# A change to a kernel

A Trainium2 kernel in raw Bass. Each change is traced through the code before it is run; then its result is given, and at the end why.

## The inputs

From the reference program:

~~~python
D_MODEL = 1024
BATCH = 1
SEQ = 512
DEPTH = 2
GRID_W = 64
D_MIX = D_MODEL
ATTN_WIDTH = D_MIX // 2
SSD_WIDTH = D_MIX - ATTN_WIDTH
HEAD_DIM = 64
N_Q_HEADS = ATTN_WIDTH // HEAD_DIM
N_KV_HEADS = 2
KV_WIDTH = N_KV_HEADS * HEAD_DIM
Q_BLOCK = 128
ROPE_THETA = 10000.0
ROPE_AXIS_DIM = HEAD_DIM // 2
SSD_HEAD_DIM = 64
SSD_HEADS = SSD_WIDTH // SSD_HEAD_DIM
SSD_GROUPS = 2
D_STATE = 128
D_CONV = 5
CONV_PAD = D_CONV // 2
CHUNK = 128
CONV_CH = SSD_WIDTH + 2 * SSD_GROUPS * D_STATE
DT_MIN = 0.001
DT_MAX = 0.1
D_IN_PROJ = ATTN_WIDTH + 2 * KV_WIDTH + SSD_WIDTH + CONV_CH + 2 * SSD_HEADS
D_FF = -(-8 * D_MODEL // (3 * 256)) * 256
EPS = 1e-6
CTX_LEN = 256
RMS_EPS = 1e-6
N_MOD = 6
SHORT_W = 3
HY_WIDTH = 512
HY_EMB = 33
HY_FF = 64
HY_FAST = 0.3
HY_SLOW = 1.5
HY_TARGET = 1e-2
HY_SHIFT = 0.05
ML_HEADS = 4
ML_HEAD_DIM = 128
ML_WIDTH = ML_HEADS * ML_HEAD_DIM
ML_CHUNK = 64
IN0_COLS = 3 * HY_WIDTH + 4 * ML_WIDTH + 4 * ML_HEADS
MLA_HEADS = 8
MLA_NOPE = 128
def setup_inputs(seed=0):
    out = dict(first_inputs(seed))
    for name, value in second_inputs(seed + 1).items():
        if name != "x":
            out[name + "_2"] = value
    return out
def setup_inputs(seed=0):
    import zlib
    import numpy as np
    out = dict(_drawn_inputs(seed))
    spreads = {}
    factors = {'q_norm_w': 8.0,
     'k_norm_w': 8.0,
     'conv_b': 3.528,
     'ssd_norm_w': 3.073,
     'norm_ffn_w': 3.036,
     'final_norm_w': 2.734,
     'ctx_2': 2.999,
     'ada_b_0_2': 2.719,
     'norm_mix_0_2': 8.0,
     'norm_ffn_0_2': 31.701,
     'hy_conv_b_2': 8.0,
     'hy_fb1_2': 8.0,
     'hy_fb2_2': 8.0,
     'hy_freq_2': 8.0,
     'ml_norm_g_2': 200.0,
     'ffn_conv_b_0_2': 49.492,
     'ada_b_1_2': 3.098,
     'norm_mix_1_2': 38.583,
     'norm_ffn_1_2': 48.178,
     'mla_q_norm_2': 47.778,
     'mla_kv_norm_2': 59.402,
     'ffn_conv_b_1_2': 64.0,
     'final_norm_2': 24.664,
     'ml_conv_w_2': 8.0,
     'ml_gate_b_2': 3.432}
    for name, (base, spread) in spreads.items():
        noise = np.random.default_rng([zlib.crc32(name.encode()), seed]).standard_normal(out[name].shape)
        drawn = base * np.exp(spread * noise) if base else spread * noise
        out[name] = jnp.asarray(drawn.astype(out[name].dtype))
    for name, factor in factors.items():
        out[name] = (out[name] * factor).astype(out[name].dtype)
    return out
~~~

## The kernel

This version passes the check below. Parts that the changes do not touch are left out, as marked.

~~~python
from contextlib import ExitStack, contextmanager
from itertools import count
import numpy as np
import concourse.bass as bass
from concourse import mybir
F32 = mybir.dt.float32
F32R = mybir.dt.float32r
ALU = mybir.AluOpType
ACT = mybir.ActivationFunctionType
AX = mybir.AxisListType
P = 128
D = 1024
KT = D // P
CTX, SEQ = 256, 512
TOK = CTX + SEQ
# ... lines 16 to 45 left out
class Ring:
# ... lines 47 to 56 left out
    def cols(self, n):
        return self.tiles[n].shape[-1]
# ... lines 59 to 76 left out
    def products(self, pe, n, outs, pairs, before=None):
# ... lines 78 to 89 left out
class Modulation:
    def __init__(self, nc, ctx, weights, out, place):
        self.w, self.out, self.tiles = weights, out, weights.shape[0]
# ... lines 93 to 98 left out
        self.ready = ctx.enter_context(nc.semaphore("conditions_ready", num=108))
# ... lines 100 to 108 left out
    def compute(self, dve):
# ... lines 110 to 113 left out
        if a < self.tiles:
# ... lines 115 to 117 left out
            dve.tensor_tensor_reduce(out=self.prod[:], in0=self.tile[:, a % 2], in1=self.cond[:, 0], scale=1.0,
                                     scalar=0.0, op0=ALU.mult, op1=ALU.add, accum_out=self.out[:, a, 0:1])
            dve.tensor_tensor_reduce(out=self.tile[:, a % 2], in0=self.tile[:, a % 2], in1=self.cond[:, 1], scale=1.0,
                                     scalar=0.0, op0=ALU.mult, op1=ALU.add,
                                     accum_out=self.out[:, a, 1:2]).then_inc(self.used, 1)
class ShiftRows:
    FIRST = 5
    COUNTS = ["row_spread", "row_copied", "up_rows_even", "up_rows_odd", "up_rows_used"]
    def __init__(self, Z, weights, shift, place):
        self.Z, self.w, self.shift, self.n = Z, weights, shift, weights.shape[0]
# ... lines 128 to 140 left out
    def compute(self, dve):
        a, self.computed = self.computed, self.computed + 1
        if 0 <= a < self.n:
# ... lines 144 to 146 left out
            dve.tensor_tensor_reduce(out=self.prod[:], in0=self.tile[:, a % 2], in1=self.row[:], scale=1.0, scalar=0.0,
                                     op0=ALU.mult, op1=ALU.add, accum_out=self.cols[:, a:a + 1]).then_inc(used, 1)
# ... lines 149 to 165 left out
class Form:
    def __init__(self, segs, cuts, base):
        self.segs, self.cuts, self.base = segs, cuts, base
# ... lines 169 to 185 left out
class Line:
# ... lines 187 to 193 left out
    def take(self, name, n):
        base = self.counts[name]
        self.counts[name] += n
        return base
# ... lines 198 to 207 left out
    def buffer(self, name, shape, offset, dtype=F32):
        return self.nc.alloc_sbuf_tensor_at(unique(name), shape, dtype, offset=self.place + offset)
    def slot(self, t, a, w):
        return self.banks[:, 2 * (t % 3):2 * (t % 3) + 2].rearrange("p b c -> p (b c)")[:, a:a + w]
    def outs(self, t, form, extra=0):
        wide = [w + extra * (n == len(form.cuts) - 1) for n, (_, w) in enumerate(form.cuts)]
        return [self.slot(t, form.base + a, w) for (a, _), w in zip(form.cuts, wide)]
# ... lines 215 to 254 left out
        self.Z, self.segs, self.after = Z, segs, after
# ... lines 256 to 260 left out
        self.before = 0
    def use(self, tiles):
        self.before = tiles
    def sums(self, pe):
        Z, S = self.Z, self.Z.K["squares"][:, self.span]
# ... lines 266 to 319 left out
class Enter(Stage):
# ... lines 321 to 327 left out
        Z, H, S = self.Z, self.H, self.Z.K["squares"]
# ... lines 329 to 339 left out
    def vector(self, dve):
        Z, H, S = self.Z, self.H, self.Z.K["squares"][:, self.span]
        for k in range(KT):
# ... lines 343 to 349 left out
            if k:
# ... lines 351 to 353 left out
                dve.tensor_tensor(S, S, self.sq[:, k % 2, self.span], ALU.add).then_inc(Z.sums_added, 1)
class Residual(Stage):
# ... lines 356 to 359 left out
        self.scaled, self.H, self.squares, self.after, self.kept, self.ada = scaled, H, squares, after, kept, ada
# ... lines 361 to 421 left out
    def vector(self, dve):
        Z, H = self.Z, self.H
        def follow(j):
# ... lines 425 to 430 left out
            if self.squares and j:
# ... lines 432 to 435 left out
                dve.tensor_tensor(S, S, self.sq[:, j % 2], ALU.add).then_inc(Z.sums_added, 1)
# ... lines 437 to 440 left out
        for j in range(self.n):
            t = self.t0 + j
            dve.wait_ge(Z.R.product, self.first + j + 1)
            for p, (a, w) in enumerate(self.segs):
                ps, x = Z.slot(t, self.form.base + self.form.at[p], w), self.x[:, j, a:a + w]
# ... lines 446 to 449 left out
                elif self.gate is None:
                    last = dve.tensor_tensor(x, ps, x, ALU.add)
                else:
                    last = dve.scalar_tensor_tensor(x, ps, self.gate(j, p), x, ALU.mult, ALU.add)
            last.then_inc(Z.evacuated, 1)
            Z.R.rest(dve, self.first + j + 2)
            if self.scaled:
                dve.wait_ge(Z.evacuated, t + 1)
                dve.tensor_tensor(self.x[:, j, self.span], self.x[:, j, self.span], self.tmp[:, j % 2, self.span],
                                  ALU.add).then_inc(Z.x_ready, 1)
# ... lines 460 to 466 left out
class Up(Stage):
# ... lines 468 to 539 left out
    def vector(self, dve):
# ... lines 541 to 571 left out
        def convolved(i):
# ... lines 573 to 576 left out
            base = self.H.form.base
            shifts = base + self.total
# ... lines 579 to 587 left out
            for p, (at, w) in enumerate(self.H.padded):
                last = dve.tensor_tensor(self.A[:, at:at + w], Z.slot(t, base + pieces[p][0], w), scale(p), ALU.mult)
# ... lines 590 to 598 left out
            dve.tensor_scalar(o, self.raw[:, lo:lo + span], taps[:, f, 1:2], bias[:, f, 0:1],
                              ALU.mult, ALU.add).then_inc(Z.conv_step, 1)
            dve.wait_ge(Z.conv_step, self.step0 + 2 * i + 1)
            dve.scalar_tensor_tensor(o, self.raw[:, lo - 1:lo - 1 + span], taps[:, f, 0:1], o,
                                     ALU.mult, ALU.add).then_inc(Z.conv_step, 1)
            dve.wait_ge(Z.conv_step, self.step0 + 2 * i + 2)
            dve.scalar_tensor_tensor(o, self.raw[:, lo + 1:lo + 1 + span], taps[:, f, 2:3], o,
                                     ALU.mult, ALU.add).then_inc(Z.conv_ready, 1)
# ... lines 607 to 611 left out
            last = dve.tensor_tensor(h[:, 0:self.total], Z.slot(t + 1, base, self.total),
# ... lines 613 to 618 left out
            for p, (at, w) in enumerate(self.H.padded):
                v, place = self.H.v[p], pieces[p][0]
                last = dve.scalar_tensor_tensor(h[:, place:place + w], h[:, place:place + w],
                                                self.rows.cols[:, 2 * f + 1:2 * f + 2] if self.rows
                                                else Z.slot(t + 1, shifts + v, 1),
                                                self.A[:, at:at + w], ALU.add, ALU.mult)
# ... lines 625 to 641 left out
class Shifted(Stage):
# ... lines 643 to 718 left out
    def vector(self, dve):
# ... lines 720 to 722 left out
        base = H.form.base
        shifts = base + H.form.total
        dve.memset(self.raw[:], 0.0).then_inc(Z.pads_zero, 1)
        self.norm.invert(dve)
        for j, (_, _, conv, _) in enumerate(self.kinds):
# ... lines 728 to 735 left out
            for p, (at, w) in enumerate(H.padded):
                a = H.tokens[p][0]
                last = dve.tensor_tensor(self.A[:, j % 2, at:at + w], Z.slot(t, base + H.pieces[p][0], w), K["rstd"][:, a:a + w],
# ... lines 739 to 751 left out
            dve.tensor_scalar(o, raw[:, lo:lo + span], self.taps[:, conv, 1:2], self.bias[:, conv, 0:1],
                              ALU.mult, ALU.add).then_inc(Z.conv_step, 1)
            dve.wait_ge(Z.conv_step, self.step0 + 2 * m + 1)
            dve.scalar_tensor_tensor(o, raw[:, lo - 1:lo - 1 + span], self.taps[:, conv, 0:1], o,
                                     ALU.mult, ALU.add).then_inc(Z.conv_step, 1)
            dve.wait_ge(Z.conv_step, self.step0 + 2 * m + 2)
            dve.scalar_tensor_tensor(o, raw[:, lo + 1:lo + 1 + span], self.taps[:, conv, 2:3], o,
                                     ALU.mult, ALU.add).then_inc(Z.conv_ready, 1)
# ... lines 760 to 785 left out
        self.after = after
# ... lines 787 to 789 left out
        self.before = tiles
# ... lines 791 to 885 left out
class Plain(Stage):
    def __init__(self, Z, tiles, rhs, form, high, low, rest=None, paired=None, also=None, after=None, home=None):
        self.also, self.after, self.home = also, after, home
# ... lines 889 to 895 left out
    def product(self, j):
        return self.Z.slot(self.t0 + j, self.form.base, self.form.total)
# ... lines 898 to 1026 left out
        self.Z, self.w, self.high, self.low, self.source, self.after = Z, w, high, low, source, after
# ... lines 1028 to 1030 left out
class Values(Stage):
# ... lines 1032 to 1084 left out
    def vector(self, dve):
# ... lines 1086 to 1097 left out
        for n, x in enumerate(self.tiles):
# ... lines 1099 to 1103 left out
            dve.tensor_tensor(x, x, self.turned, ALU.add).then_inc(on["rope_turned"], 1)
# ... lines 1105 to 1232 left out
class FirstMix(Stage):
# ... lines 1234 to 1243 left out
    def __init__(self, Z, c, layer, H, norm, h_base):
# ... lines 1245 to 1250 left out
        def buf(name, shape, dtype=F32, offset=None):
            size = int(np.prod(shape[1:])) * ROW
# ... lines 1253 to 1255 left out
            b = Z.buffer(name, shape, offset, dtype)
# ... lines 1257 to 1269 left out
        self.S = buf("states", [P, 2, 3, SEQ])
# ... lines 1271 to 1391 left out
    def tiles_vector(self, dve):
# ... lines 1393 to 1399 left out
        for j, name in enumerate(IN_TILES):
# ... lines 1401 to 1422 left out
            if 0 <= m < 8:
# ... lines 1424 to 1426 left out
                for q in range(1, 5):
                    if q > 1:
                        self.wait(dve, "tap", 3 * m + q - 1)
                    dve.scalar_tensor_tensor(o, self.raw[:, m % 2, q:q + SEQ], taps[:, m, q:q + 1], o, ALU.mult,
                                             ALU.add).then_inc(on["tap"] if q < 4 else on["conv_done"], 1)
# ... lines 1432 to 1504 left out
    def rope_vector(self, dve):
# ... lines 1506 to 1524 left out
        for d in range(2):
            last = dve.tensor_tensor(self.sel[:, 8 * d:8 * d + 8], ident[:, 32 * d:32 * d + 8],
                                     ident[:, 64 + 32 * d:72 + 32 * d], ALU.add)
# ... lines 1528 to 1531 left out
        for i in range(5):
# ... lines 1533 to 1554 left out
            dve.tensor_tensor(t2, x, t2, ALU.add).then_inc(on["roped"], 1)
# ... lines 1556 to 1911 left out
    def ssd_vector(self, dve):
# ... lines 1913 to 1919 left out
        step.step(dve.tensor_tensor(self.dt[:], raw, bias, ALU.add))
# ... lines 1921 to 1923 left out
        step.step(dve.scalar_tensor_tensor(self.dt[:], self.dt[:], 0.0, self.dta[:], ALU.max, ALU.add))
# ... lines 1925 to 1944 left out
        for i in range(2, 6):
# ... lines 1946 to 1950 left out
            dve.tensor_tensor(at, at, self.bank(BANK_AUX), ALU.add).then_inc(on["aux_free"], 1)
        def diag(h):
# ... lines 1953 to 1956 left out
            dve.tensor_tensor(self.Dg[:, h % 2], Z.banks[:, 0:2].rearrange("p d (t c) -> p d t c", t=LT),
                              self.mc[:, h % 2], ALU.add).then_inc(on["diag"], 1)
# ... lines 1959 to 1962 left out
        def skip(h):
# ... lines 1964 to 1966 left out
            dve.scalar_tensor_tensor(x, x, c("d_skip", self.layer)[r:r + 64, n:n + 1], self.bank(BANK_AUX)[r:r + 64],
                                     ALU.mult, ALU.add).then_inc(on["skipped"], 1)
# ... lines 1969 to 2001 left out
    def ssd_pool(self, pool):
# ... lines 2003 to 2024 left out
        def masked(h):
# ... lines 2026 to 2028 left out
            pool.tensor_tensor(self.mc[:, h % 2], masks, by, ALU.add).then_inc(on["masked"], 1)
# ... lines 2030 to 2053 left out
class Gates:
    AT = 16
    COUNTS = ["gates_in", "gates_step", "gates_abs", "gates_exp", "gates_log", "gate_rows", "gate_cols", "gate_cols_copied"]
    def __init__(self, Z, X):
        self.Z, self.G = Z, X[:, 4]
# ... lines 2059 to 2092 left out
    def vector(self, dve, j):
        Z, on = self.Z, self.Z.mix
        if j == self.AT + 1:
# ... lines 2096 to 2098 left out
            self.chain.step(dve.tensor_copy(self.t, self.G[64:128]))
            dve.scalar_tensor_tensor(self.u, self.t, -1.0, self.t, ALU.mult, ALU.max).then_inc(on["gates_abs"], 1)
        if j == self.AT + 2:
            dve.wait_ge(on["gates_log"], 1)
            self.chain.step(dve.scalar_tensor_tensor(self.t, self.t, 0.0, self.u, ALU.min, ALU.subtract))
            self.scans(dve, self.b, self.one, self.t, ALU.mult, ALU.add)
        if j == self.AT + 3:
            self.chain.step(dve.tensor_tensor(self.a, self.G[0:64], self.b, ALU.subtract))
            self.scans(dve, self.M, self.a, self.a, ALU.max, ALU.max)
        if j == self.AT + 4:
            self.chain.step(dve.tensor_tensor(self.em, self.M, self.b, ALU.add))
# ... lines 2110 to 2114 left out
class Cells(Stage):
# ... lines 2116 to 2124 left out
    def __init__(self, Z, c, gates, project, hy, qk, og, X, dram):
# ... lines 2126 to 2130 left out
        def buf(name, shape, dtype=F32):
            b = Z.buffer(name, shape, at[0], dtype)
            at[0] += -(-int(np.prod(shape[1:])) * ROW // LINE) * LINE
            return b
        self.S = buf("scores", [P, 6, TOK])
# ... lines 2136 to 2193 left out
        for seg in (1, 0):
# ... lines 2195 to 2264 left out
        Mb, S, Dc = self.Mb, self.S, self.Dc
# ... lines 2266 to 2317 left out
    def vector(self, dve):
        Z, on, K = self.Z, self.Z.mix, self.Z.K
        Mb, S, Dc, Pw, dn, vt, hy = self.Mb, self.S, self.Dc, self.Pw, self.dn, self.vt, self.hy
        chain = Chain(dve, on["cells_step"])
        def mask(q):
# ... lines 2323 to 2328 left out
            dve.scalar_tensor_tensor(self.exponents[:, q % 2], Mb[:, n % 2, j * P:(j + 1) * P],
                                     self.gates.acol[:, j, r:r + 1], K["mask_f"] if d == 0 else K["mask_b"],
                                     ALU.add, ALU.add).then_inc(on["cell_masked"], 1)
        def quotient(n):
# ... lines 2333 to 2343 left out
            if d:
                dve.wait_ge(on["cells_out"], n + 1)
                chain.step(dve.tensor_tensor(self.tokens(h), self.tokens(h), self.part[:], ALU.add))
        def mean(h):
            dve.wait_ge(on["cell_squares"], h + 1)
            dve.tensor_reduce(self.sq[:, h], self.X[:, h].rearrange("p (i c) -> p i c", i=6), AX.X,
                              ALU.add).then_inc(on["cell_means"], 1)
# ... lines 2351 to 2356 left out
                                                                                      i=3)).then_inc(on["v_cells_copied"], 1)
            if h == 1:
                mask(0)
        for n, (h, d) in enumerate(self.RUNS):
            for m, j in enumerate(self.ORDER[d]):
                q = 6 * n + m
                if d == 0:
                    last = [k for k, (g, t, _) in enumerate(self.SCORES) if (g, t) == (h, j)][-1]
                    dve.wait_ge(on["cell_scores_copied"], last + 1)
                if q + 1 < 48:
                    mask(q + 1)
                dve.wait_ge(on["cell_decays"], q + 1)
                if q >= 2:
                    dve.wait_ge(on["cell_weights_used"], q - 1)
                for a, w in self.spans(d, j):
                    last = dve.tensor_tensor(Pw[:, m % 2, a:a + w], Dc[:, m % 2, a:a + w], S[:, j, a:a + w], ALU.mult)
                last.then_inc(on["cell_weights"], 1)
                if m == 1 and n:
                    quotient(n - 1)
                if m == 4 and d == 0:
                    x = hy[:, 8 + h]
                    dve.tensor_tensor(x, x, hy[:, 4 + h], ALU.mult).then_inc(on["hyena_gated"], 1)
                if m == 5 and d == 0 and h:
                    mean(h - 1)
        def inverse(n, heads):
            dve.wait_ge(on["cell_root"], n)
            dve.reciprocal(self.sq[:, heads], self.sq[:, heads]).then_inc(on["cell_inverse"], 1)
            dve.wait_ge(on["cell_inverse"], n)
        def normed(h):
            x = self.X[:, 4 + h].rearrange("p (i c) -> p i c", i=6)
            dve.tensor_tensor(x, x, self.sq[:, h].unsqueeze(2).broadcast_to([P, 6, P]),
                              ALU.mult).then_inc(on["cells_normed"], 1)
        def gated(h):
            dve.wait_ge(on["cells_turned"], h + 1)
            dve.scalar_tensor_tensor(self.X[:, 4 + h].rearrange("p (b t) -> p b t", b=2), self.turned(h)[:, :, 0:3 * P],
                                     self.c("ml_norm")[:, h:h + 1], self.og[:, h].rearrange("p (b t) -> p b t", b=2),
                                     ALU.mult, ALU.mult).then_inc(on["cells_gated"], 1)
        quotient(7)
        inverse(1, slice(0, 3))
        normed(0)
        mean(3)
        normed(1)
        normed(2)
        gated(0)
        inverse(2, slice(3, 4))
        normed(3)
        for h in range(1, 4):
            gated(h)
HYENA_DFT, HYENA_TOKENS = 49664, 81344
def hyena_early(nc, base):
    def over(name, shape, offset):
        return nc.alloc_sbuf_tensor_at(unique(name), shape, F32, offset=base + offset)
    dft = [over("ctx_dft", [P, 2, 2, P], HYENA_DFT), over("dft", [P, 2, 4, 2 * P], HYENA_DFT + 4 * P * ROW)]
    tokens = [over("ctx_g_tokens", [P, 2, SEQ], HYENA_TOKENS + 4 * SEQ * ROW),
              over("g_tokens", [P, 4, SEQ], HYENA_TOKENS)]
    return dft, tokens
def hyena(nc, K, c, hy, dram, mixed, high, low, base, end, early):
    HALVES_OF = [(0, CTX), (CTX, SEQ)]
    ORDER = [(1, 0), (1, 1), (0, 0)]
    with ExitStack() as ctx:
        def over(name, shape, offset):
            return nc.alloc_sbuf_tensor_at(unique(name), shape, F32, offset=offset)
        at = [base + 12 * TOK * ROW]
        def sb(name, shape):
            offset = at[0]
            at[0] += int(np.prod(shape[1:])) * ROW
            return over(name, shape, offset)
        fw = sb("filter_w", [64, 2 * SEQ + 64 + 64])
        hid = sb("filter_hidden", [64, TOK])
        last_row = sb("first_hidden_column", [64, 2, P])
        dc0 = sb("ctx_filter_decay", [P, 2, SEQ])
        assert at[0] == base + HYENA_DFT
        F, gt = early
        at[0] += 10 * P * 2 * ROW
        fl0 = sb("ctx_filters", [P, 2, 2, SEQ])
        dc_at = at[0]
        dc = [dc0, sb("filter_decay", [P, 4, SEQ])]
        I = [sb("ctx_idft", [P, 2, 1, 2, P])]
        turns_by = sb("bias_diagonals", [P, 4, P])
        assert at[0] <= base + HYENA_TOKENS
# ... lines 2437 to 2442 stand in the diff
        ab = sb("products", [P, 2, 2, 2, SEQ])
# ... lines 2444 to 2450 stand in the diff
        pt = ctx.enter_context(nc.psum_tensor(unique("hyena_ps"), [P, 4, 2, 512], F32))
        with stage(nc, "mlp_in", "decay_in", "inverse_in", "mlp_ready", "mlp_read", "angle_ready",
                   "sine_ready", "even_ready", "odd_ready", "odd_copied", "even_read",
                   "weights_combined", "columns_zero", "columns_ready", "bias_turned", "filters_ready", "shaped", "spectrum", "y_ready", "left", "left_hi", "left_lo", "dve_step") as (
                block, mlp_in, decay_in, inverse_in, mlp_ready, mlp_read, angle_ready,
                sine_ready, even_ready, odd_ready, odd_copied, even_read,
                weights_combined, columns_zero, columns_ready, bias_turned, filters_ready, shaped, spectrum, y_ready, left, left_hi, left_lo, dve_step):
            @block.sync
            def _(sp):
                sp.dma_start(fw[:], dram["filter_w"]).then_inc(mlp_in, 16)
                for seg in (1, 0):
                    sp.dma_start(dc[seg][:], dram[f"decay{seg}"]).then_inc(decay_in, 16)
                for seg in (1, 0):
                    sp.dma_start(I[seg][:], dram[f"idft{seg}"]).then_inc(inverse_in, 16)
                sp.wait_ge(inverse_in, 32)
            @block.tensor
            def _(pe):
                def mlp(n, slot):
                    for seg, (a, w) in enumerate(SEGS):
                        lhs, x = (K["consts"][0:33, 4, 0:64], K["rstd"][0:33, a:a + w]) if n == 0 else (K["consts"][0:64, 4, 64:P], first[:, a:a + w])
                        mm = pe.matmul(pt[0:64, slot, seg, 0:w], lhs, x, start=True, stop=True)
                    mm.then_inc(mlp_ready, 1)
                def half(slot, p, seg, k, data, ready):
                    S = 1 + seg
                    for q in range(2):
                        for s in range(S):
                            mm = pe.matmul(pt[:, slot, q], F[seg][:, q, p * S + s, k * P:(k + 1) * P],
                                           data(q, p * S + s), start=s == 0, stop=s == S - 1)
                    mm.then_inc(ready, 1)
                def filters(slot, seg, p, s):
                    t0 = HALVES_OF[seg][0] + 2 * P * s + p
                    first_row = p == 0 and s == 0
                    for q in range(2):
                        mm = pe.matmul(pt[:, slot, q], hid[:, t0:t0 + 2 * P - 1:2], fwc[:, q], start=True,
                                       stop=not first_row)
                        if first_row:
                            mm = pe.matmul(pt[:, slot, q], last_row[:, seg], fw[:, 128 + SEQ:128 + 2 * SEQ], start=False,
                                           stop=True)
                    mm.then_inc(filters_ready, 1)
                g = lambda seg: (lambda q, t: gt[seg][:, t])
# ... lines 2491 to 2532 stand in the diff
                    a, L2 = HALVES_OF[seg][0], HALVES_OF[seg][1] // 2
                    for p in range(2):
                        if k == 0:
                            pe.matmul(out[:, p * L2:(p + 1) * L2], turns_by[:, m],
                                      hy[:, 8 + m, a + p:a + p + 2 * L2 - 1:2], start=p == 0 or not seg, stop=False)
                        for q in range(2):
                            mm = pe.matmul(out[:, p * L2:(p + 1) * L2], data[:, p, q, m * P:(m + 1) * P],
                                           I[seg][:, q, k, p], start=False, stop=k == seg and q == 1 and (p == 1 or not seg))
                    return mm
                long = lambda m: pt[:, 3 * (m // 2), m % 2]
                short = lambda m: pt[:, 2, m // 2, (m % 2) * CTX:(m % 2 + 1) * CTX]
                pe.wait_ge(bias_turned, 4)
                pe.wait_ge(spectrum, 1)
                pe.wait_ge(odd_copied, 6)
                for m in range(4):
                    mm = back(short(m), 0, m, 0, cg[2])
                mm.then_inc(y_ready, 1)
                pe.wait_ge(spectrum, 2)
                pe.wait_ge(even_read, 5)
                pe.wait_ge(odd_copied, 5)
                for m in range(4):
                    back(long(m), 1, m, 0, cg[0])
                pe.wait_ge(spectrum, 3)
                for m in range(4):
                    back(long(m), 1, m, 1, cg[1]).then_inc(y_ready, 1)
            LEAVES = [(seg, m) for seg in (0, 1) for m in range(4)]
            def by_parity(x, seg):
                a, L = HALVES_OF[seg]
                return x[:, a:a + L].rearrange("p (t r) -> p r t", r=2)
            def parts(x, seg):
                return x[:, 0:HALVES_OF[seg][1]].rearrange("p (r t) -> p r t", r=2)
            @block.scalar
            def _(act):
                def sine(n, out):
                    act.wait_ge(angle_ready, n + 1)
                    act.activation(out, u[:], ACT.Sin).then_inc(sine_ready, 1)
                def odds(n, slot):
                    act.wait_ge(odd_ready, n + 1)
                    if n >= 2:
                        act.wait_ge(even_read, n - 1)
                    act.activation(odd[n % 2], pt[:, slot], ACT.Copy).then_inc(odd_copied, 1)
                sine(0, first[:])
                for m in range(4):
# ... lines 2576 to 2594 stand in the diff
                    act.activation(by_parity(high[:, 4 + m], seg), parts(made[n % 2], seg), ACT.Copy).then_inc(left_hi, 1)
            @block.vector
            def _(dve):
                chain = Chain(dve, dve_step)
                MAGIC, INV = 12582912.0, float(np.float32(1 / (2 * np.pi)))
                HI = 6.28125
                MID = float(np.float32(2 * np.pi - HI))
                LO = float(2 * np.pi - HI - MID)
                def angle(n, slot):
                    dve.wait_ge(mlp_ready, n + 1)
                    if n:
                        dve.wait_ge(sine_ready, n)
                    for seg, (a, w) in enumerate(SEGS):
                        last = dve.tensor_scalar(u[:, a:a + w], pt[0:64, slot, seg, 0:w], c("filter_b")[0:64, n:n + 1],
                                                 c("filter_freq")[0:64, 0:1], ALU.add, ALU.mult)
                    last.then_inc(mlp_read, 1)
                    dve.wait_ge(mlp_read, n + 1)
                    chain.step(dve.tensor_scalar(r[:], u[:], INV, MAGIC, ALU.mult, ALU.add))
                    chain.step(dve.tensor_scalar(r[:], r[:], MAGIC, None, ALU.subtract))
                    for part in (HI, MID, LO):
                        chain.step(dve.scalar_tensor_tensor(u[:], r[:], -part, u[:], ALU.mult, ALU.add))
                    dve.tensor_scalar(u[:], u[:], 3.1415925, -3.1415925, ALU.min, ALU.max).then_inc(angle_ready, 1)
                def combine(n, slot, out):
                    dve.wait_ge(even_ready, n + 1)
                    dve.wait_ge(odd_copied, n + 1)
                    dve.tensor_tensor(out[:, 0], pt[:, slot], odd[n % 2], ALU.add)
                    dve.tensor_tensor(out[:, 1], pt[:, slot], odd[n % 2], ALU.subtract).then_inc(even_read, 1)
                def shape(n, slot, seg, t):
# ... lines 2623 to 2634 stand in the diff
                    dve.tensor_tensor(G[:, 1], ab[:, :, 0, 0], ab[:, :, 1, 0], ALU.subtract).then_inc(spectrum, 1)
                def leave(n, y):
                    seg, m = LEAVES[n]
                    if n >= 2:
                        dve.wait_ge(left_lo, 4 + n - 1)
                    dve.tensor_tensor(parts(made[n % 2], seg), parts(y, seg), by_parity(hy[:, m], seg),
                                      ALU.mult).then_inc(left, 1)
                def rest(n):
                    seg, m = LEAVES[n]
                    dve.wait_ge(left_hi, 4 + n + 1)
                    dve.tensor_tensor(by_parity(low[0][:, m], seg), parts(made[n % 2], seg),
                                      by_parity(high[:, 4 + m], seg).bitcast(F32), ALU.subtract).then_inc(left_lo, 1)
                dve.memset(last_row[:], 0.0).then_inc(columns_zero, 1)
                angle(0, 0)
                dve.wait_ge(mlp_in, 16)
# ... lines 2650 to 2675 stand in the diff
                    leave(n, pt[:, 3 * (m // 2), m % 2] if seg else pt[:, 2, m // 2, (m % 2) * CTX:(m % 2 + 1) * CTX])
                    if n:
                        rest(n - 1)
                rest(len(LEAVES) - 1)
class Mla:
    def __init__(self, Z, nc, K, c, dram):
        self.nc, self.K = nc, K
        at = lambda name, shape, offset, dtype=F32: Z.buffer(name, shape, offset, dtype)
        self.base = Z.place
        self.kv = [at("kv_latents", [P, 2, TOK], 2 * TOK * ROW * n, F32R) for n in range(2)]
        first = 4 * TOK * ROW
        self.q = [at("q_latents", [P, 3, SEQ], first + 3 * SEQ * ROW * n, F32R) for n in range(2)]
        raw_at = first + 6 * SEQ * ROW
        self.raw = at("down", [P, 5, TOK], raw_at)
        self.vt = at("v_tokens", [P, 6, D], first)
        kr_at = raw_at + 5 * TOK * ROW
        assert first + 6 * D * ROW <= kr_at
        self.kr = at("rope_keys", [P, TOK], kr_at)
        w_at = -(-(kr_at + TOK * ROW) // PHASE) * PHASE
        self.w = [at(name, [P, 2, D], w_at + 2 * D * ROW * n, dtype)
                  for n, (name, dtype) in enumerate((("w_v", F32), ("w_v_hi", F32R), ("w_v_lo", F32R)))]
        self.kl = at("keys_lo", [P, KT, TOK], w_at, F32R)
        top = w_at + KT * TOK * ROW
        self.kv_squares = at("kv_squares", [P, 2, TOK], top)
        self.q_squares = at("q_squares", [P, 3, SEQ], top + 2 * TOK * ROW)
        assert top + 2 * TOK * ROW + 3 * SEQ * ROW <= Z.raw_at
        self.Hm = [at("mixed", [P, KT, SEQ], top + KT * SEQ * ROW * n, F32R) for n in range(2)]
        top += 2 * KT * SEQ * ROW
        self.qs = at("stacked_queries", [P, 8, SEQ], top, F32R)
        top += 8 * SEQ * ROW
        self.krh, self.krl = (at(name, [P, TOK], top + TOK * ROW * n, F32R)
                              for n, name in enumerate(("rope_keys_hi", "rope_keys_lo")))
        top += 2 * TOK * ROW
        self.qr = at("rope_queries", [P, 4, SEQ], top)
        self.turned = at("turned", [P, SEQ], top + 4 * SEQ * ROW)
        self.turned_at = Z.place + top
        assert top + 2 * 6 * SEQ * ROW <= Z.end and top + 5 * SEQ * ROW <= Z.end
        self.kh = nc.alloc_sbuf_tensor_at("keys_hi", [P, KT, TOK], F32R, offset=K["x_at"])
        self.latents = Latents(Z, c, self.raw, self.kv, self.q, self.kv_squares, self.q_squares)
    def stages(self, Z, dram, down):
        own, both = form_of(SEGS[1:]), form_of(SEGS)
        weights = ValueWeights(Z, *self.w, dram["mla_uv"], down.first + 1)
        uq = Plain(Z, 12, own.operand(self.q), own, lambda j: self.Hm[0][:, j], lambda j: self.Hm[1][:, j], self.qr, 8,
                   also=weights, after=self.latents.q_ready)
        values = Values(Z, weights, self.latents, self.vt, self.qr, self.kr[:], self.qs, self.krh[:], self.krl[:],
                        self.turned[:], uq.t0 + 8, down.out0 + 6)
        uk = Plain(Z, 8, both.operand(self.kv), both, lambda j: self.kh[:, j], lambda j: self.kl[:, j],
                   home=lambda act: act.wait_ge(Z.kept, 16))
        return weights, uq, values, uk
    def attend(self):
        def parts(h, q0):
            qh, ql = (x[:, h, q0:q0 + P] for x in self.Hm)
            kh, kl, qs = self.kh[:, h], self.kl[:, h], self.qs[:, h, q0:q0 + P]
            return [(qh, kh), (qh, kl), (ql, kh), (qs, self.krh), (qs, self.krl)]
        attention(self.nc, self.K, 8, TOK, self.latents.q_cols, parts,
                  lambda h, t: self.vt[:, t, h * P:(h + 1) * P], P, lambda h: [x[:, h] for x in self.Hm],
                  self.base, self.turned_at)
HY_T, OG_T, MQ_T, MK_T, MV_T = 0, 12, 16, 20, 24
CONSTS = ["ident", "ones", "ones64", "swap", "le", "ge", "gt", "lt", "mask_f", "mask_b"]
ROW = 4
ROOM = 784
LINE = 64
PHASE = 256
def weight_tiles(ins):
    out = []
    def take(w):
        out.extend(w[n] for n in range(w.shape[0]))
    def feed_forward(up, down):
        for half in range(2):
            take(up[half * 2 * HALF:(half + 1) * 2 * HALF])
            take(down[:, :, half * UNIT:(half + 1) * UNIT])
    for n in "01":
        take(ins[f"w_in{n}"])
        take(ins[f"w_out{n}"])
        feed_forward(ins[f"w_up{n}"], ins[f"w_down{n}"])
    take(ins["w_in2"])
    take(ins["w_out20"])
    feed_forward(ins["w_up20"], ins["w_down20"])
    take(ins["mla_down"])
    take(ins["mla_uq"])
# ... lines 2756 to 2759 left out
class Places:
    def __init__(self, nc):
        self.base = (nc.sbuf_base + PHASE - 1) // PHASE * PHASE
        self.size = nc.sbuf_usable_end // PHASE * PHASE - self.base
    def line(self, nc, K, R, high, M=None, mix=()):
        return self.arrange(Line(nc, K, R, self.base, M, mix), high)
# ... lines 2766 to 2773 left out
def pair_at(nc, name, shape, offset):
    size = shape[1] * shape[2] * ROW
    return (nc.alloc_sbuf_tensor_at(unique(name + "_hi"), shape, F32R, offset=offset),
            nc.alloc_sbuf_tensor_at(unique(name + "_lo"), shape, F32R, offset=offset + size))
# ... lines 2778 to 2789 left out
def feed_forward(Z, nc, X, H, norm, h_base, segs, conv=None, gate=None, H2=None, ada=False, down_ada=False,
# ... lines 2791 to 2794 left out
    for half in range(2):
        up = Up(Z, half * HALF, H, hid, norm if half == 0 else None, h_base if half == 0 else None, conv, ada, rows)
        hidden = lambda pe, k, up=up: pe.wait_ge(Z.hidden_split, up.split0 + k + 1)
        down = Residual(Z, KT, rhs, X, segs, gate, scaled=conv is None, H=H2 if half else None, squares=bool(half),
                        after=hidden, ada=down_ada and not half, twice=twice if half else None,
                        shifts=shifts if half else None)
        out += [up, *(last if half else ()), down]
# ... lines 2802 to 2846 left out
class Finish(Stage):
    def __init__(self, Z, c, raw, gains, fine_gain):
        self.Z, self.c, self.raw, self.gains, self.fine_gain = Z, c, raw, gains, fine_gain
    def vector(self, dve):
# ... lines 2851 to 2853 left out
        for layer in range(2):
            mod = self.raw[:, layer * 6 * KT:(layer + 1) * 6 * KT]
            for v in range(2):
                chain.step(dve.tensor_tensor(mod[:, :, v], mod[:, :, v], c("ada_b", layer), ALU.add))
            for s, name in ((1, "norm_mix2"), (4, "norm_ffn2")):
                for v in range(2):
                    o = self.gains[layer][:, s // 4, :, v]
                    chain.step(dve.tensor_scalar(o, mod[:, s * KT:s * KT + KT, v], 1.0, None, ALU.add))
                    chain.step(dve.tensor_tensor(o, o, c(name, layer), ALU.mult))
        chain.step(dve.tensor_tensor(self.fine_gain, self.gains[0][:, 0, :, 0], c("final_norm_w"), ALU.mult))
def build(nc, ins, places, out, stop=None):
    K = {"stop": stop}
    with ExitStack() as ctx:
        def sb(name, shape):
            return ctx.enter_context(nc.sbuf_tensor(name, shape, F32))
# ... lines 2869 to 2872 left out
        V = sb("vectors", list(ins["vectors"].shape))
# ... lines 2874 to 2902 left out
        M = Modulation(nc, ctx, ins["ada"], mod, spots.base + 2 * HALF * SEQ * ROW)
# ... lines 2904 to 2952 left out
        with nc.sbuf_tensor("held_hyena", [P, 12 * TOK], F32):
            mixed_hi, mixed_lo, cells_lo = (
                nc.alloc_sbuf_tensor_at(unique(name), [P, n, TOK], F32R, offset=spots.base + at * TOK * ROW)
                for name, n, at in (("mixed_hi", KT, 12), ("mixed_lo", 4, 20), ("cells_lo", 4, 4)))
            hyena(nc, K, c, hy, ins, X, mixed_hi, (mixed_lo, cells_lo), spots.base, spots.base + spots.size, cells.early)
# ... lines 2958 to 2991 left out
def tiled(w):
    k, n = w.shape
# ... lines 2994 to 2996 left out
def on_partitions(v):
    v = v.reshape(-1, v.shape[-1])
    return v.T.reshape(-1, P, v.shape[0]).transpose(1, 0, 2).reshape(P, -1)
def padded(v):
    out = np.zeros((P,) + v.shape[1:], np.float32)
    out[:v.shape[0]] = v
# ... lines 3003 to 3025 left out
    for seg, (_, L) in enumerate(SEGS):
# ... lines 3027 to 3033 left out
        S = L // (2 * P)
# ... lines 3035 to 3044 left out
def lay_out(i):
# ... lines 3046 to 3114 left out
    for name, v in vec.items():
        places[name] = (at, v.shape[1])
        at += v.shape[1]
    a["vectors"] = np.concatenate(list(vec.values()), axis=1)
    return {k: np.ascontiguousarray(v) for k, v in a.items()}, places
def kernel(**inputs):
# ... lines 3121 to 3124 left out
    ins = {name: nc.dram_tensor(f"in_{name}", a.shape, F32, kind="ExternalInput").ap()
# ... lines 3126 to 3132 left out
~~~

## The check

Each version is built for the chip and then run in the instruction-level simulator with its race detector on. The run must end, and the outputs must be finite and agree with the reference within bounds. A version can fail by a data race, a semaphore race, a deadlock, NaN or inf, wrong values, a read of memory that it has not written, or a refusal by the build. The simulator fills memory that was never written with NaN and refuses most reads of bytes that still belong to an earlier tile.

## Change 1, to the kernel above

~~~diff
--- before.py
+++ after.py
@@ -2437,6 +2437,7 @@
         at[0] = base + HYENA_TOKENS
         fl = [fl0, sb("filters", [P, 2, 4, SEQ])]
         cf = over("f_combined", [P, 2, 2, SEQ], dc_at)
+        short_f = over("ctx_f_combined", [P, 2, 2, SEQ], base + 4 * TOK * ROW)
         I.append(sb("idft", [P, 2, 2, 2, 2 * P]))
         cg = [sb("g_combined", [P, 2, 2, SEQ]) for _ in ORDER]
         ab_at = at[0]
@@ -2444,7 +2445,7 @@
         assert at[0] <= end
         u, r, first = (over(name, [64, TOK], ab_at + n * TOK * ROW)
                        for n, name in enumerate(("angle", "turns", "first_hidden")))
-        fwc = over("filter_w_combined", [64, 2, SEQ], ab_at + 4 * TOK * ROW)
+        fwc = over("filter_w_combined", [64, 2, SEQ], base + 4 * TOK * ROW + 4 * SEQ * ROW)
         spare = mixed[:, 0:4].rearrange("p n t -> p (n t)")
         made = [spare[:, (4 + n) * SEQ:(5 + n) * SEQ] for n in range(2)]
         odd = [spare[:, 2 * SEQ * n:2 * SEQ * (n + 1)].rearrange("p (q w) -> p q w", q=2) for n in range(2)]
@@ -2491,42 +2492,41 @@
                 f = lambda seg: (lambda q, t: fl[seg][:, q, t])
                 mlp(0, 0)
                 half(1, 1, 1, 0, g(1), odd_ready)
+                pe.wait_ge(mlp_read, 1)
+                half(0, 0, 1, 0, g(1), even_ready)
                 pe.wait_ge(sine_ready, 1)
                 mlp(1, 2)
-                half(0, 0, 1, 0, g(1), even_ready)
-                half(3, 0, 1, 1, g(1), even_ready)
+                half(3, 0, 0, 0, g(0), even_ready)
+                pe.wait_ge(odd_copied, 1)
+                half(1, 1, 0, 0, g(0), odd_ready)
                 pe.wait_ge(even_read, 1)
                 half(0, 1, 1, 1, g(1), odd_ready)
-                pe.wait_ge(odd_copied, 1)
-                half(1, 0, 0, 0, g(0), even_ready)
                 pe.wait_ge(mlp_read, 2)
-                half(2, 1, 0, 0, g(0), odd_ready)
                 pe.wait_ge(sine_ready, 2)
                 pe.wait_ge(weights_combined, 2)
+                pe.wait_ge(columns_ready, 1)
+                filters(2, 0, 0, 0)
                 pe.wait_ge(even_read, 2)
-                pe.wait_ge(columns_ready, 1)
-                filters(3, 0, 0, 0)
+                filters(3, 0, 1, 0)
                 pe.wait_ge(odd_copied, 2)
-                filters(0, 0, 1, 0)
+                half(1, 0, 1, 1, g(1), even_ready)
+                pe.wait_ge(shaped, 1)
+                half(2, 0, 0, 0, f(0), even_ready)
+                pe.wait_ge(shaped, 2)
+                pe.wait_ge(odd_copied, 3)
+                half(0, 1, 0, 0, f(0), odd_ready)
+                filters(3, 1, 0, 0)
                 pe.wait_ge(even_read, 3)
-                filters(1, 1, 0, 0)
-                pe.wait_ge(odd_copied, 3)
-                filters(2, 1, 0, 1)
-                pe.wait_ge(shaped, 1)
-                filters(3, 1, 1, 0)
-                pe.wait_ge(shaped, 2)
+                filters(1, 1, 0, 1)
+                pe.wait_ge(even_read, 4)
+                filters(2, 1, 1, 0)
+                pe.wait_ge(odd_copied, 4)
                 filters(0, 1, 1, 1)
-                pe.wait_ge(shaped, 3)
-                half(1, 0, 0, 0, f(0), even_ready)
                 pe.wait_ge(shaped, 4)
-                half(2, 1, 0, 0, f(0), odd_ready)
-                pe.wait_ge(shaped, 5)
                 half(3, 0, 1, 0, f(1), even_ready)
                 pe.wait_ge(shaped, 6)
                 half(0, 1, 1, 0, f(1), odd_ready)
-                pe.wait_ge(even_read, 4)
                 half(1, 0, 1, 1, f(1), even_ready)
-                pe.wait_ge(odd_copied, 4)
                 half(2, 1, 1, 1, f(1), odd_ready)
                 pe.wait_ge(inverse_in, 32)
                 def back(out, seg, m, k, data):
@@ -2576,19 +2576,19 @@
                     act.activation(turns_by[:, m], K["ident"], ACT.Copy,
                                    scale=c("hy_bias")[:, m:m + 1]).then_inc(bias_turned, 1)
                 odds(0, 1)
+                odds(1, 1)
                 sine(1, hid[:])
                 act.wait_ge(sine_ready, 2)
                 act.wait_ge(columns_zero, 1)
                 act.activation(last_row[:, 0, 0:1], hid[:, 0:1], ACT.Copy, scale=-1.0)
                 act.activation(last_row[:, 1, 0:1], hid[:, CTX:CTX + 1], ACT.Copy,
                                scale=-1.0).then_inc(columns_ready, 1)
-                odds(1, 0)
-                odds(2, 2)
+                odds(2, 0)
+                odds(3, 0)
+                odds(4, 0)
                 act.wait_ge(shaped, 6)
                 for m in range(4, 8):
                     act.activation(high[:, m - 4], mixed[:, m], ACT.Copy).then_inc(left_hi, 1)
-                odds(3, 2)
-                odds(4, 0)
                 odds(5, 2)
                 for n, (seg, m) in enumerate(LEAVES):
                     act.wait_ge(left, n + 1)
@@ -2623,12 +2623,14 @@
                     dve.wait_ge(filters_ready, n + 1)
                     dve.tensor_tensor(fl[seg][:, :, t], pt[:, slot], dc[seg][:, t].unsqueeze(1).broadcast_to([P, 2, SEQ]),
                                       ALU.mult).then_inc(shaped, 1)
-                def multiply(n, unit):
+                def multiply(n, unit, cf):
                     G = cg[unit]
                     dve.wait_ge(even_read, 4 + n)
                     dve.tensor_tensor(ab[:, 0], G[:], cf[:], ALU.mult)
                     dve.tensor_tensor(ab[:, 1, :, 0], G[:, :, 1], cf[:, :, 0], ALU.mult)
                     chain.step(dve.tensor_tensor(ab[:, 1, :, 1], G[:, :, 0], cf[:, :, 1], ALU.mult))
+                def add(n, unit):
+                    G = cg[unit]
                     dve.tensor_tensor(ab[:, 0, :, 0], ab[:, 0, :, 0], ab[:, 0, :, 1], ALU.add)
                     chain.step(dve.tensor_tensor(ab[:, 1, :, 0], ab[:, 1, :, 0], ab[:, 1, :, 1], ALU.subtract))
                     dve.tensor_tensor(G[:, 0], ab[:, :, 0, 0], ab[:, :, 1, 0], ALU.add)
@@ -2650,26 +2652,32 @@
                 dve.tensor_tensor(fwc[:, 0], fw[:, 128:128 + SEQ], fw[:, 128 + SEQ:], ALU.add).then_inc(weights_combined, 1)
                 dve.tensor_tensor(fwc[:, 1], fw[:, 128 + SEQ:], fw[:, 128:128 + SEQ],
                                   ALU.subtract).then_inc(weights_combined, 1)
+                combine(0, 0, cg[0])
                 angle(1, 2)
-                combine(0, 0, cg[0])
-                combine(1, 3, cg[1])
-                combine(2, 1, cg[2])
+                combine(1, 3, cg[2])
                 dve.wait_ge(decay_in, 32)
-                for n, (slot, seg, t) in enumerate(((3, 0, 0), (0, 0, 1), (1, 1, 0), (2, 1, 1), (3, 1, 2), (0, 1, 3))):
-                    shape(n, slot, seg, t)
+                shape(0, 2, 0, 0)
+                shape(1, 3, 0, 1)
+                combine(2, 1, cg[1])
+                combine(3, 2, short_f)
+                shape(2, 3, 1, 0)
+                shape(3, 1, 1, 1)
+                multiply(0, 2, short_f)
+                shape(4, 2, 1, 2)
+                shape(5, 0, 1, 3)
+                dve.wait_ge(shaped, 6)
+                add(0, 2)
+                combine(4, 3, cf)
+                multiply(1, 0, cf)
+                add(1, 0)
+                dve.wait_ge(spectrum, 2)
+                combine(5, 1, cf)
+                multiply(2, 1, cf)
+                add(2, 1)
                 for m in range(4):
                     dve.wait_ge(left_hi, m + 1)
                     dve.tensor_tensor(low[1][:, m], mixed[:, 4 + m], high[:, m].bitcast(F32),
                                       ALU.subtract).then_inc(left_lo, 1)
-                dve.wait_ge(shaped, 6)
-                combine(3, 1, cf)
-                multiply(0, 2)
-                dve.wait_ge(spectrum, 1)
-                combine(4, 3, cf)
-                multiply(1, 0)
-                dve.wait_ge(spectrum, 2)
-                combine(5, 1, cf)
-                multiply(2, 1)
                 dve.wait_ge(spectrum, 3)
                 for n, (seg, m) in enumerate(LEAVES):
                     dve.wait_ge(y_ready, n - 2 if seg else 1)
~~~

### Trace

1. The diff, hunk by hunk.
 - Hunk 1 adds `short_f`, [P,2,2,SEQ], at `base + 4*TOK*ROW`.
 - Hunk 2 moves `fwc` from `ab_at + 4*TOK*ROW` to `base + 4*TOK*ROW + 4*SEQ*ROW`.
 - Hunk 3 reorders the PE halves and filters over slots 0 to 3 of `pt`, with new waits on `mlp_read`, `odd_copied`, `even_read` and `shaped`.
 - Hunk 4 reorders ACT's `odds`: slots are now 1,1,0,0,0,2.
 - Hunk 5 splits `multiply` into `multiply(n, unit, cf)` and `add`.
 - Hunk 6 reorders DVE and moves the `low[1]` loop behind the last `add`.

2. Bytes of the new places, relative to base. `short_f` covers 12288 to 20480. `fwc` covers 20480 to 24576. `low[1]` is `cells_lo` at 4*TOK*ROW, covering 12288 to 24576, so both new buffers lie exactly inside it. Could `low[1]` be written too early? Its writer is the DVE loop after `add(2, 1)`. The last read of `short_f` is `multiply(0, 2, short_f)`, which ends in `chain.step`. The last read of `fwc` is `filters(0, 1, 1, 1)`, whose `filters_ready` 6 DVE awaits in `shape(5, 0, 1, 3)`. Both come first.

3. Is anything else live in 12288 to 24576? If `hy` starts at base, as `held_hyena` with 12*TOK suggests, this is `hy[:, 4:8]`. `hyena` reads only `hy[:, m]` for m below 4 and `hy[:, 8 + m]`. The last use of `hy[:, 4 + h]` is `dve.tensor_tensor(x, x, hy[:, 4 + h], ALU.mult)` in `Cells`. The allocation of `hy` is left out, so this rests on the layout shown.

4. PE order with slots and counts.
 - mlp(0) slot 0. Odd 1 slot 1. After `mlp_read` 1, even 1 slot 0.
 - After `sine_ready` 1, mlp(1) slot 2. Even 2 slot 3 (first use). After `odd_copied` 1, odd 2 slot 1. After `even_read` 1, odd 3 slot 0.
 - After `mlp_read` 2, filter 1 slot 2. After `even_read` 2, filter 2 slot 3. After `odd_copied` 2, even 3 slot 1.
 - After `shaped` 1, even 4 slot 2. After `shaped` 2 and `odd_copied` 3, odd 4 slot 0 and filter 3 slot 3.
 - After `even_read` 3, filter 4 slot 1. After `even_read` 4, filter 5 slot 2. After `odd_copied` 4, filter 6 slot 0.
 - After `shaped` 4, even 5 slot 3. After `shaped` 6, odd 5 slot 0, even 6 slot 1, odd 6 slot 2.
 Each write has its slot's previous reader behind a wait: slot 3's filter 3 overwrites what `shape(1, 3, 0, 1)` read (`shaped` 2), and slot 1's even 6 what `shape(3, 1, 1, 1)` read (covered by 6). No bank is written under a reader.

5. Do the consumers name the same slots? Evens are 0,3,1,2,3,1, and `combine` uses (0,0),(1,3),(2,1),(3,2),(4,3),(5,1). Odds are 1,1,0,0,0,2, as in ACT. Filters are 2,3,3,1,2,0, and `shape` uses 2,3,3,1,2,0. Indices t = p*S + s give 0,1 for seg 0 and 0,1,2,3 for seg 1, as the shapes have them. The pairs also agree: n=1 is seg 0 on both sides and goes to `cg[2]`; n=2 is seg 1, k=1, and goes to `cg[1]`. `back` reads `cg[2]` for short, then `cg[0]` and `cg[1]` for k=0 and 1.

6. The `odd` buffers. `odds(2)` overwrites odd[0] after `even_read` 1; `odds(3)` overwrites odd[1] after 2; `odds(5)` overwrites odd[1] after 4, when `combine(3)` has read it. All of these are held by `act.wait_ge(even_read, n - 1)`.

7. Overlay of `fl[1]` on the tokens. `fl[1]` starts at 81344 and runs to 97728; `g_tokens` and `ctx_g_tokens` fill 81344 to 93632. The first write into it is `shape(2, 3, 1, 0)`. The last read of g is even 3, and `combine(2, 1, cg[1])` has already waited `even_ready` 3. The Trainium skill's tensor engine page says matmuls complete in program order, so odd 3 is finished too. `shape(0)` and `shape(1)`, which precede that `combine`, write only `fl0` at 59904 and cannot reach the tokens.

8. Overlay of `cf` on `dc[1]` at 68096. The first `cf` write is now `combine(4, 3, cf)`, behind `dve.wait_ge(shaped, 6)`, so every decay read is over. `combine(3)` happens before `shape(2)`, but writes `short_f`, which is away from `dc[1]`.

9. Overlay of `ab` (130496 to 146880) on `u`, `r`, `first`. `multiply(0)` now runs while filters 5 and 6 may still be running. They read `hid`, `last_row`, `fw` and `fwc`, and `fwc` has left the `ab` area. The last read of `u` is `sine(1)`; PE waited `sine_ready` 2 before even 4, which DVE awaited. `first` was read by mlp(1), earlier on PE. Nothing live remains there.

10. DVE hazards after the split. `multiply(0)` waits `even_read` 4, covering `cg[2]` (2) and `short_f` (4). `add(0, 2)` reads `ab` after the earlier `chain.step`. The removed wait was `dve.wait_ge(spectrum, 1)`: can `multiply(1)` overwrite `ab` under the last op of `add(0)`? `multiply(1)` waits `even_read` 5, incremented by `combine(4)`'s second op, which is behind `add(0)` on DVE's strict FIFO. The printed `combine` orders its own first op through the same kind of later increment. `combine(5)` rewrites `cf` after `multiply(1)`'s `chain.step`, and `spectrum` 2 is waited besides.

11. Is there a cycle? ACT's `odds(1, 1)` before `sine(1)` needs `odd_ready` 2, which needs `sine_ready` 1 and `odd_copied` 1; both are earlier on ACT. DVE's `combine(0)` before `angle(1)` needs even 1, which needs only `mlp_read` 1. `combine(3)` needs odd 4, behind `shaped` 2 and `odd_copied` 3, both obtainable. `shape(5)` needs `odd_copied` 4, and `odds(3)` waits `odd_ready` 4 and `even_read` 2. `odds(4)` needs `shaped` 6 through PE, and DVE reaches that without `odd_copied` 5. `combine(5)` needs `odds(5)`, which sits behind four `high` copies needing `shaped` 6. All of it drains.

12. ACT's `high[:, 0:4]` spans 36864 to 49152, over `fw`, `hid`, `last_row` and part of `dc0`. It is written after `shaped` 6, when filters and shapes are done. The tail: short outputs use slot 2 after `odd_copied` 6; long ones use slots 0 and 3 after `odd_copied` 5 and `even_read` 5. `leave` follows `spectrum` 3, so `low[0]` over `fl0` and `cf` is safe. `leave(2)` waits `left_lo` 5, reached after four loop increments and `rest(0)`.

13. Weighing: no fault was found. The riskiest new access is `short_f` and `fwc` in the `cells_lo` bytes, closed by the DVE loop on `low[1]` standing after `add(2, 1)` and by `hy[:, 4:8]` being dead. The next is the `ab` reuse, closed by `dve.wait_ge(even_read, 4 + n)`. The forecast is a pass, with leftover doubt about the unseen placement of `hy`.

Verdict before the run: it passes the check (chance of passing: 90 in 100).

### Result

The version passed the check.

## Why change 1 passed

A near version failed with a data race:

~~~text
RaceCondition: Single-core race (core 0)
WRITE(products_153_15489) without proper synchronization with prior op READ(filter_w_combined_157_15493) which is PE instruction #7473, but this WRITE is only synchronized with PE instructions through #7470.
Prior Instruction I-15563 :  PE Matmult wait:S[odd_copied]>=4 out=[dt.float32@hyena_ps_158_set:[[4096, 128], [1, 512]]] in=[dt.float32@filter_w_combined_157_15493_set:[[1024, 64], [1, 512]], dt.float32@filter_hidden_139_15475_set+513:[[768, 64], [2, 128]]] start_tensor_calc=True stop_tensor_calc=True tile_size=(64, 128) tile_position=(0, 0) 
[cut]
~~~

From that version to this one:

~~~diff
--- before.py
+++ after.py
@@ -2446,5 +2446,5 @@
         u, r, first = (over(name, [64, TOK], ab_at + n * TOK * ROW)
                        for n, name in enumerate(("angle", "turns", "first_hidden")))
-        fwc = over("filter_w_combined", [64, 2, SEQ], ab_at + 4 * TOK * ROW)
+        fwc = over("filter_w_combined", [64, 2, SEQ], base + 4 * TOK * ROW + 4 * SEQ * ROW)
         spare = mixed[:, 0:4].rearrange("p n t -> p (n t)")
         made = [spare[:, (4 + n) * SEQ:(5 + n) * SEQ] for n in range(2)]
@@ -2526,7 +2526,7 @@
                 half(3, 0, 1, 0, f(1), even_ready)
                 pe.wait_ge(shaped, 6)
-                half(1, 1, 1, 0, f(1), odd_ready)
-                half(2, 0, 1, 1, f(1), even_ready)
-                half(0, 1, 1, 1, f(1), odd_ready)
+                half(0, 1, 1, 0, f(1), odd_ready)
+                half(1, 0, 1, 1, f(1), even_ready)
+                half(2, 1, 1, 1, f(1), odd_ready)
                 pe.wait_ge(inverse_in, 32)
                 def back(out, seg, m, k, data):
@@ -2550,5 +2550,5 @@
                 pe.wait_ge(spectrum, 2)
                 pe.wait_ge(even_read, 5)
-                pe.wait_ge(odd_copied, 6)
+                pe.wait_ge(odd_copied, 5)
                 for m in range(4):
                     back(long(m), 1, m, 0, cg[0])
@@ -2586,9 +2586,9 @@
                 odds(2, 0)
                 odds(3, 0)
-                odds(4, 1)
+                odds(4, 0)
                 act.wait_ge(shaped, 6)
                 for m in range(4, 8):
                     act.activation(high[:, m - 4], mixed[:, m], ACT.Copy).then_inc(left_hi, 1)
-                odds(5, 0)
+                odds(5, 2)
                 for n, (seg, m) in enumerate(LEAVES):
                     act.wait_ge(left, n + 1)
@@ -2672,5 +2672,5 @@
                 add(1, 0)
                 dve.wait_ge(spectrum, 2)
-                combine(5, 2, cf)
+                combine(5, 1, cf)
                 multiply(2, 1, cf)
                 add(2, 1)
~~~

The weak place is `multiply(0, 2, short_f)`, which now writes `ab` before `shape(4, 2, 1, 2)` and `shape(5, 0, 1, 3)`. At that point DVE has waited only for `filters_ready` 4, through `shape(3, 1, 1, 1)`, so PE may still be reading `fwc` for the last two filters. The line that keeps this right is `fwc = over("filter_w_combined", [64, 2, SEQ], base + 4 * TOK * ROW + 4 * SEQ * ROW)`. It puts `fwc` at base + 20480 to 24576, far from `ab` at base + 130496 to 146880.

The near version kept `ab_at + 4 * TOK * ROW`. That is byte 12288 of the 16384 in `ab`, so `fwc` was its last 4096 bytes. The message names a write to `products` against PE #7473, which reads `filter_w_combined` with `filter_hidden` at +513. With `t0 = 256 + 256 + 1`, this is `filters(0, 1, 1, 1)`. Synchronisation reached only #7470, likely the last matmul of `filters(1, 1, 0, 1)`. The writing line is not named; likely it is the `ab[:, 1, :, 0]` product.

The rule, from the code and the message: a write over bytes that another engine reads needs a wait that covers the last reader. The new home is freed in time, because `low[1]` is written only after `add(2, 1)`.

The trace in hindsight. The forecast was right. Step 9 decided it: it saw that `multiply(0)` may run under filters 5 and 6 and that "`fwc` has left the `ab` area". The near version's race is exactly that overlap. Step 2 closed the new home against `low[1]`. One sentence of step 9 is false, without effect on the verdict: filters 5 and 6 do not read `last_row` or `fw`. Both have p = 1, so `first_row` is false and they read only `hid` and `fwc`; the last filter that reads `last_row` and `fw` is `filters(3, 1, 0, 0)`. Step 3, and the doubt kept in step 13, rested on the allocation of `hy`, which is left out; the clean run settles for the checker that nothing live is harmed there. The dropped `spectrum` 1 wait of step 10 also raised no report, while its effect on a chip is not run.

To carry over. When a multiply into an overlaid scratch buffer is moved ahead of the last users of another buffer in the same bytes, compute both byte ranges and check that the writer's waits cover the final reader, or that the buffer has moved to bytes that are dead until its last read.
